# A change to a kernel

A Trainium2 kernel in raw Bass. Each change is traced through the code before it is run; then its result is given, and at the end why.

## The inputs

From the reference program:

~~~python
D_MODEL = 1024
BATCH = 1
SEQ = 256
DEPTH = 1
DEC_BATCH = 8
DEC_SEQ = 16
PAST_LEN = 128
CHUNK = 64
HEAD_DIM = 64
H_A = 8
H_B = 8
D_A = H_A * 2 * HEAD_DIM
D_B = H_B * HEAD_DIM
BAND_CHUNKS = 8
REL_CLIP = 128
Q_BLOCK = 128
SPLITS = [D_A, 2 * D_A, 3 * D_A, 3 * D_A + D_B, 3 * D_A + 2 * D_B, 3 * D_A + 3 * D_B,
          3 * D_A + 3 * D_B + D_MODEL]
N_IN = 3 * D_A + 3 * D_B + 2 * D_MODEL
N_EXPERTS = 64
TOP_K = 8
N_GROUP = 8
TOPK_GROUP = 4
D_EXPERT = 256
ROUTED_SCALE = 2.5
EXPERT_BLOCK = 256
ALPHA = (2 * DEPTH) ** 0.25
BETA = (8 * DEPTH) ** -0.25
LN_EPS = 1e-5
NEG = -1e30
kernel_name = "streaming_diffattn_chunkband_moe_step"
~~~

The reference program's inputs, by name, type and shape:

~~~text
x_prompt: float32 [1, 256, 1024]
x_sample: float32 [8, 16, 1024]
cache_k_diff: float32 [1, 8, 128, 8, 2, 64]
cache_v_diff: float32 [1, 8, 128, 8, 128]
cache_k_band: float32 [1, 8, 128, 8, 64]
cache_v_band: float32 [1, 8, 128, 8, 64]
c_prompt: float32 [1, 1024]
c_sample: float32 [8, 1024]
w_ada: float32 [1, 1024, 6144]
b_ada: float32 [1, 6144]
w_in: float32 [1, 1024, 6656]
b_in: float32 [1, 6656]
lambda_q1: float32 [1, 64]
lambda_k1: float32 [1, 64]
lambda_q2: float32 [1, 64]
lambda_k2: float32 [1, 64]
subln_g: float32 [1, 128]
rel_bias: float32 [1, 8, 257]
p_a: float32 [1, 1024, 1024]
p_b: float32 [1, 512, 1024]
w_out: float32 [1, 1024, 1024]
ln1_g: float32 [1, 1024]
ln1_b: float32 [1, 1024]
w_router: float32 [1, 1024, 64]
e_bias: float32 [1, 64]
w1: float32 [1, 64, 1024, 256]
w3: float32 [1, 64, 1024, 256]
w2: float32 [1, 64, 256, 1024]
ws1: float32 [1, 1024, 256]
ws3: float32 [1, 1024, 256]
ws2: float32 [1, 256, 1024]
ln2_g: float32 [1, 1024]
ln2_b: float32 [1, 1024]
~~~

## The kernel

This version passes the check below. Parts that the changes do not touch are left out, as marked.

~~~python
from contextlib import ExitStack
import concourse.bass as bass
import concourse.mybir as mybir
import numpy as np
ALU = mybir.AluOpType
ACT = mybir.ActivationFunctionType
AX = mybir.AxisListType
F32 = mybir.dt.float32
F16 = mybir.dt.float16
I32 = mybir.dt.int32
U32 = mybir.dt.uint32
F32R = mybir.dt.float32r
P = 128
D = 1024
KD = D // P
SEQ, NSEQ, NF, PAST = 256, 8, 16, 128
NC = 1 + NSEQ
NT = 3
TOK = NT * P
CHUNK = 64
HD = 64
HA = HB = 8
DA, DB = HA * 2 * HD, HB * HD
NU = 12
CLIP = 128
N_IN = 3 * DA + 3 * DB + 2 * D
CW = 512
E, TOPK, NG, TOPG, F = 64, 8, 8, 4, 256
# ... lines 29 to 31 left out
XB = E + (TOK * TOPK - E * (BASE + 1)) // SLOTS
NBLK = PAIRS + XB
# ... lines 34 to 37 left out
SM = HD ** -0.5
# ... lines 39 to 63 left out
def make_link(eng, sem):
    count = [0]
    def link(ins):
        count[0] += 1
        ins.then_inc(sem, 1)
        eng.wait_ge(sem, count[0])
# ... lines 70 to 73 left out
def condition_and_project(nc, t, constants):
    PS = t.PS
    with ExitStack() as ctx:
        sb = lambda n, s, d=F32: ctx.enter_context(nc.sbuf_tensor(n, s, d))
        sem = t.phase_semaphore
        NM = 2 * D // CW
        ORDER = (2, 0, 3, 1)
        spare = t.alibi_p[:, :, :].rearrange("p h x -> p (h x)")
        mod_T = spare[:, 0:NM * P].rearrange("p (c n) -> p c n", c=NM)
        mod_c = spare[:, NM * P:2 * NM * P].rearrange("p (c n) -> p c n", c=NM)
        c_rows = spare[0:NC, 2 * NM * P:2 * NM * P + D]
        bias_c = t.obT[:, :, :].rearrange("p k q -> p (k q)")[:, 0:NM * P].rearrange("p (c n) -> p c n", c=NM)
        nT, cT, u_hi, u_lo, w_hi, w_lo = t.hT, t.cT, t.u_hi, t.u_lo, t.w_hi, t.w_lo
        ln = layer_norm_state(t, sb, sem, "_1")
        c_in, bias_in, x_in = sem("c_in"), sem("bias_in"), [sem(f"x_in{n}") for n in range(NT)]
        ada_in = [sem(f"ada_in{i}") for i in range(2 * NM)]
        flat = [x[:, :, :].rearrange("p a b -> p (a b)") for x in (t.qT, t.kT, t.V)]
        ada = [x[:, 4 * CW * h:4 * CW * h + 4 * CW] for x in flat for h in range(2)]
        ada += [x[:, :, :].rearrange("p a b -> p (a b)")[:, 0:4 * CW] for x in (t.oaT, t.band_p)]
        ada = [x.rearrange("p (k n) -> p k n", k=4) for x in ada]
        silu_done, ct_mm, ct_zero, ct_done = sem("silu_done"), sem("ct_mm"), sem("ct_zero"), sem("ct_done")
        n_done, nt_mm, nt_ev = sem("n_done"), sem("nt_mm"), sem("nt_ev")
        ada_mm, ada_ev, modt_mm, modt_ev = sem("ada_mm"), sem("ada_ev"), sem("modt_mm"), sem("modt_ev")
        u_done, ut_hi, ut_lo = sem("u_done"), sem("ut_hi"), sem("ut_lo")
        cond_step = sem("cond_dve")
        keys = t.X[:, :, :].rearrange("p n d -> p (n d)").rearrange("p (a n d) -> p a n d", a=2, n=NT)
        b_col = sb("b_col", [P, NU])
        lent = t.hT[:, :, :].rearrange("p k q -> p (k q)")
        b_row = lent[:, 0:2 * CW].rearrange("p (i n) -> p i n", i=2)
        gate = lent[:, 2 * CW:4 * CW].rearrange("p (i n) -> p i n", i=2)
        b_q = lent[:, 4 * CW:4 * CW + 2 * P].rearrange("p (i n) -> p i n", i=2)
        mod_q = lent[:, 5 * CW:5 * CW + 2 * P].rearrange("p (i n) -> p i n", i=2)
        win_in = [sem(f"win_in{i}") for i in range(2)]
        wada = (t.oaT[:, :, :].rearrange("p k q -> p (k q)").rearrange("p (k n) -> p k n", n=CW),
                t.obT[:, :, :].rearrange("p k q -> p (k q)")[:, 0:2 * CW].rearrange("p (k n) -> p k n", n=CW))
        A0, NA = 2 * D // CW, 4 * D // CW
# ... lines 110 to 116 stand in the diff
        z_mm, z_ev_act, z_ev_dve = sem("z_mm"), sem("z_ev_act"), sem("z_ev_dve")
        kt_mm, kt_ev, v_out = sem("kt_mm"), sem("kt_ev"), sem("v_out")
        k_out = [sem(f"k_out{i}") for i in range(2)]
        NCH = N_IN // CW
        RC = [c for c in range(NCH) if c not in QC]
        KEYS = list(KC)
        FLIPS = 6
        jobs = [(c, i) for c in range(NCH) for i in range(4 if c in QC else NT)]
        of_chunk = [[n for n, j in enumerate(jobs) if j[0] == c] for c in range(NCH)]
        act_jobs = [n for n, (c, _) in enumerate(jobs) if c in QC]
        dve_jobs = [n for n, (c, _) in enumerate(jobs) if c not in QC]
        block = ctx.enter_context(nc.Block())
        def half_used(eng, i):
            if i % 2:
                eng.wait_ge(z_mm, of_chunk[i // 2][-1] + 1)
            else:
                eng.wait_ge(half0_mm, i // 2 + 1)
        @block.sync
        def _(sp):
            def load_w(i):
                if i < 2 * NCH:
                    if i >= 2:
                        sp.wait_ge(lo_done, i - 1)
                    sp.dma_start(t.raw[:, i % 2], half_of(t.w_in, i)).then_inc(win_in[i % 2], 16)
            def load_ada(idx):
                for h in range(2):
                    sp.dma_start(ada[2 * idx + h], half_of(t.w_ada, 2 * ORDER[idx] + h)).then_inc(ada_in[2 * idx + h], 16)
            def load_late_ada(c):
                if c:
# ... lines 146 to 164 left out
            with nc.allow_non_contiguous_dma(reason="128 x 12 bias values, one column each"):
                for u0, c0, n in ((0, 0, 8), (8, 3 * DA, 4)):
                    sp.dma_start(b_col[:, u0:u0 + n], t.b_in[0, c0:c0 + P * n].rearrange("(u p) -> p u", p=P)).then_inc(bin_in, 16)
# ... lines 168 to 172 left out
            for c in range(1, NCH):
                if c == 2:
                    constants.sync_late(sp, t.band_p)
# ... lines 176 to 214 left out
        def _(pe):
# ... lines 216 to 226 left out
            def turn_mod(idx):
# ... lines 228 to 230 left out
                pe.transpose(PS[:, 6 + idx % 2, 0:P], mod_c[:, idx], t.ident[:, :]).then_inc(modt_mm, 1)
            def transpose_keys(c):
                for i in range(NT):
# ... lines 234 to 237 left out
                    for m in range(4):
                        mm = pe.transpose(PS[:, 6 + n % 2, P * m:P * m + P], keys[:, KEYS.index(c) % 2, i, P * m:P * m + P], t.ident[:, :])
                    mm.then_inc(kt_mm, 1)
            def project(n, h):
                c, i = jobs[n]
                g = 2 * c + h
                if n >= 5 and h == 0:
                    o = n - 5
                    if o in act_jobs:
                        pe.wait_ge(z_ev_act, act_jobs.index(o) + 1)
                    else:
                        pe.wait_ge(z_ev_dve, dve_jobs.index(o) + 1)
                for k in range(4):
                    K = 4 * h + k
                    for part, (u_part, w_part) in enumerate(((0, 0), (0, 1), (1, 0))):
                        w = w_lo[:, g % 2, k] if w_part else w_hi[:, g % 2, k]
                        start, stop = K + part == 0, K == KD - 1 and part == 2
                        if c in QC:
                            u = u_lo[:, :, K] if u_part else u_hi[:, K].rearrange("p (n q) -> p n q", n=NT)
                            mm = pe.matmul(PS[:, n % 5, 0:TOK].rearrange("p (n q) -> p n q", n=NT), w[:, P * i:P * i + P], u, start=start, stop=stop)
# ... lines 258 to 266 left out
            for k in range(KD):
                mm = pe.transpose(PS[:, 0, NC * k:NC * k + NC], c_rows[:, P * k:P * k + P], t.ident[0:NC, 0:NC])
            mm.then_inc(ct_mm, 1)
            pe.wait_ge(ct_done, 1)
            for n in range(6):
# ... lines 272 to 275 left out
                for k in range(4):
                    mm = pe.transpose(PS[:, n % 4, P * k:P * k + P], t.X[:, tile, P * (4 * half + k):P * (4 * half + k) + P], t.ident[:, :])
# ... lines 278 to 292 left out
            for c in range(NCH):
# ... lines 294 to 299 left out
                if c == FLIPS:
                    pe.wait_ge(kt_ev, 2 * NT)
                    constants.tensor(pe, t.band_p)
# ... lines 303 to 314 left out
        def _(act):
            k_done = [0]
            def hi_part(i):
                if i < 2 * NCH:
                    act.wait_ge(win_in[i % 2], 16 * (i // 2 + 1))
                    if i >= 2:
                        half_used(act, i - 2)
                    act.copy(w_hi[:, i % 2].rearrange("p k n -> p (k n)"), t.raw[:, i % 2].rearrange("p k n -> p (k n)")).then_inc(hi_done, 1)
            def turn_keys(c):
                for i in range(NT):
                    k_done[0] += 1
                    act.wait_ge(kt_mm, k_done[0])
                    u0 = KC[c] // P
                    act.copy(t.kT[:, u0:u0 + 4, P * i:P * i + P],
                             PS[:, 6 + (k_done[0] - 1) % 2].rearrange("p (u q) -> p u q", u=4)).then_inc(kt_ev, 1)
            for n in range(2):
                act.dma_start(t.X[:, n], t.x_prompt[0, P * n:P * n + P]).then_inc(x_in[n], 16)
            act.dma_start(t.X[:, 2], t.x_sample.rearrange("b s d -> (b s) d")).then_inc(x_in[2], 16)
            act.wait_ge(c_in, 32)
            act.activation(c_rows[:, :], c_rows[:, :], ACT.Silu).then_inc(silu_done, 1)
            for j in range(4):
                src = t.b_ada.rearrange("l (c j n) -> l j c n", j=4, n=P)[:, j, 0:NM]
                act.dma_start(bias_c[32 * j:32 * j + 32], src.to_broadcast([32, NM, P])).then_inc(bias_in, 16)
            for n in range(6):
                tile, half = n // 2, n % 2
                act.wait_ge(nt_mm, n + 1)
                act.copy(nT[:, 4 * half:4 * half + 4, P * tile:P * tile + P],
                         PS[:, n % 4].rearrange("p (k q) -> p k q", k=4)).then_inc(nt_ev, 1)
            for half in range(2):
                hi_part(half)
# ... lines 345 to 363 stand in the diff
                        act.activation(gate[:, m % 2], gate[:, m % 2], ACT.Sigmoid).then_inc(g_sig, 1)
                        act.wait_ge(g_sig, m + 1)
                        act.dma_start(t.gates[c - GC[0], P * i:P * i + P], gate[:, m % 2]).then_inc(g_out[m % 2], 16)
                if c - 1 in KC:
                    turn_keys(c - 1)
            for i in range(2):
                act.wait_ge(g_out[i], 16 * NT * len(GC) // 2)
        @block.vector
        def _(dve):
            link = make_link(dve, cond_step)
            def lo_part(i):
                if i < 2 * NCH:
                    dve.wait_ge(hi_done, i + 1)
                    dve.tensor_tensor(w_lo[:, i % 2], t.raw[:, i % 2], w_hi[:, i % 2].bitcast(F32), ALU.subtract).then_inc(lo_done, 1)
            def mod_rows(idx):
                dve.wait_ge(ada_mm, idx + 1)
                dve.tensor_tensor(mod_c[:, idx], PS[:, 4 + idx % 2, 0:P], bias_c[:, ORDER[idx]], ALU.add).then_inc(ada_ev, 1)
            def mod_columns(idx):
                dve.wait_ge(modt_mm, idx + 1)
                dve.tensor_scalar(mod_T[:, idx], PS[:, 6 + idx % 2, 0:P], 0.0 if idx % 2 else 1.0, None, ALU.add).then_inc(modt_ev, 1)
                dve.wait_ge(modt_ev, idx + 1)
            def modulate(half):
                ks = slice(4 * half, 4 * half + 4)
                samples = nT[:, ks, 2 * P:3 * P].rearrange("p k (b q) -> p k b q", q=NF)
                each = [mod_T[:, 2 * half + i].rearrange("p (j r) -> p j r", j=4)[:, :, 1:NC].unsqueeze(3).to_broadcast([P, 4, NSEQ, NF])
                        for i in range(2)]
                link(dve.tensor_tensor(samples, samples, each[0], ALU.mult))
                dve.tensor_tensor(samples, samples, each[1], ALU.add)
                for j in range(4):
                    prompt = nT[:, 4 * half + j, 0:2 * P]
                    ins = dve.tensor_scalar(prompt, prompt, mod_T[:, 2 * half, 32 * j:32 * j + 1],
                                            mod_T[:, 2 * half + 1, 32 * j:32 * j + 1], ALU.mult, ALU.add)
                    if j % 2:
                        ins.then_inc(u_done, 1)
                for m in range(2 * half, 2 * half + 2):
                    dve.wait_ge(ut_hi, m + 1)
                    by_tile = lambda x: x[:, 2 * m:2 * m + 2].rearrange("p k (n q) -> p n k q", n=NT)
                    dve.tensor_tensor(u_lo[:, :, 2 * m:2 * m + 2], by_tile(nT), by_tile(u_hi).bitcast(F32), ALU.subtract).then_inc(ut_lo, 1)
            def late_mod(c):
                if c < NA:
                    dve.wait_ge(ada2_mm, c + 1)
                    if c >= 2:
                        dve.wait_ge(mod_out[c % 2], 64 * (c // 2))
                    dve.tensor_tensor(mod_q[:, c % 2], PS[:, 5, 0:P], b_q[:, c % 2], ALU.add).then_inc(ada2_ev, 1)
            dve.memset(cT[:, :, :], 0.0).then_inc(ct_zero, 1)
            dve.wait_ge(ct_zero, 1)
            dve.wait_ge(ct_mm, 1)
            dve.tensor_copy(cT[:, :, 0:NC], PS[:, 0, 0:KD * NC].rearrange("p (k r) -> p k r", k=KD)).then_inc(ct_done, 1)
            for n in range(NT):
                dve.wait_ge(x_in[n], 16)
                layer_norm(dve, link, ln, t.X[:, n], t.X[:, n])
                dve.sem_inc(n_done, 1)
            dve.wait_ge(bias_in, 64)
            dve.wait_ge(nt_ev, 6)
            for half in range(2):
                mod_rows(2 * half)
                lo_part(half)
                mod_columns(2 * half)
                mod_rows(2 * half + 1)
                mod_columns(2 * half + 1)
                modulate(half)
            for c in range(NCH):
                if c:
# ... lines 427 to 432 stand in the diff
                if c == FLIPS:
                    constants.vector_late(dve)
                if c in QC:
                    continue
                b = RC.index(c)
                dve.wait_ge(brow_in[b % 2], 16 * (b // 2 + 1))
                if c == KEYS[0]:
                    dve.wait_ge(constants.rev_out, 16)
                for n in of_chunk[c]:
                    i = jobs[n][1]
                    dve.wait_ge(z_mm, n + 1)
                    if c in GC:
                        m = NT * (c - GC[0]) + i
                        if m >= 2:
                            dve.wait_ge(g_out[m % 2], 16 * (m // 2))
                        dve.tensor_tensor(gate[:, m % 2], PS[:, n % 5], b_row[:, b % 2], ALU.add).then_inc(g_add, 1)
                        dve.wait_ge(g_add, m + 1)
                        dve.sem_inc(z_ev_dve, 1)
                        continue
                    if c == KEYS[2] and i == 0:
                        dve.wait_ge(k_out[0], 48)
                    dst = keys[:, KEYS.index(c) % 2, i] if c in KC else t.V[:, i, VC[c]:VC[c] + CW]
                    dve.tensor_tensor(dst, PS[:, n % 5], b_row[:, b % 2], ALU.add).then_inc(z_ev_dve, 1)
def attention_constants(t, sb, sb_early):
    sem = t.phase_semaphore
    NR = 3 * CLIP
    fall_s = sb("fall_s", [P, PAST + NF])
    flip, flip16 = sb("flip", [P, P]), sb("flip16", [P, P])
# ... lines 461 to 475 left out
    PS = t.PS
# ... lines 477 to 508 left out
    def scalar(act):
        act.wait_ge(lamd_done, 1)
        act.activation(lame[:, :], lamd[:, :], ACT.Exp).then_inc(lame_done, 1)
    def vector_early(dve):
        link = make_link(dve, dve_step)
# ... lines 514 to 516 left out
        dve.tensor_reduce(lamd[:, :], lamp[:, :, :], AX.X, ALU.add).then_inc(lamd_done, 1)
# ... lines 518 to 521 left out
        dve.tensor_copy(flip[:, :], t.ident[:, ::-1])
        dve.tensor_copy(flip16[:, :].rearrange("p (h q) -> p h q", q=NF),
                        t.ident[:, :].rearrange("p (h q) -> p h q", q=NF)[:, :, ::-1]).then_inc(flip_done, 1)
# ... lines 525 to 528 left out
        for h in range(HA):
            dve.tensor_scalar(t.alibi_p[:, h], df[:, :], -2.0 ** -(h + 1), None, ALU.mult)
# ... lines 531 to 538 left out
        for g in range(2):
            dve.tensor_scalar(t.sbias[:, g], xn[:, :], slope[:, g:g + 1], None, ALU.mult)
# ... lines 541 to 543 left out
        idv = t.ident[:, :].rearrange("p (i j q) -> p i j q", i=4, j=2)
# ... lines 545 to 548 left out
    def vector_late(dve):
        for n in range(5):
            dve.wait_ge(flip_mm, n + 1)
            if n < 4:
                ins = dve.tensor_copy(t.band_p[:, 2 * n:2 * n + 2].rearrange("p h x -> p (h x)"), PS[:, 6 + n % 2])
            else:
                ins = dve.tensor_copy(t.sbias[:, 2], PS[:, 6, 0:PAST + NF])
            ins.then_inc(flip_ev, 1)
        dve.wait_ge(flip_ev, 5)
        dve.memset(t.band_p[0:CHUNK, :, 192:256], -1e30)
# ... lines 559 to 567 left out
def attention_prompt(nc, t):
    PS = t.PS
    GR = [(tile, g) for tile in range(2) for g in range(6)]
    with ExitStack() as ctx:
        sb = lambda n, s, d=F32: ctx.enter_context(nc.sbuf_tensor(n, s, d))
        sem = t.phase_semaphore
        L = sb("L", [P, 2, 2, 2, 256])
        mx = sb("mx", [P, 2, 4])
        lsum = sb("lsum", [P, 2, 4])
        A = sb("A", [P, 2, 4, 256])
        AT = sb("AT", [P, 2, 8, P])
        O = sb("O", [P, 2, DA])
        OBt = sb("OBt", [P, 2, DB])
        sq = sb("sq", [P, DA])
        ss = sb("ss", [P, HA])
        sc_mm, lg_done, exp_done, a_done = sem("sc_mm"), sem("lg_done"), sem("exp_done"), sem("a_done")
        at_mm, at_ev, pv_mm, o_done, o_norm, ot_mm, ot_ev = (sem(x) for x in
            ("at_mm", "at_ev", "pv_mm", "o_done", "o_norm", "ot_mm", "ot_ev"))
        dve_step = sem("prompt_dve")
        ms_done, rms_done = sem("ms_done"), sem("rms_done")
        block = ctx.enter_context(nc.Block())
        def heads(g, j, hh):
            return (slice(64 * j, 64 * j + 64), 2 * g + hh)
        @block.sync
        def _(sp):
            for b in range(2):
                load_key_cache(sp, t, b)
        @block.gpsimd
        def _(pool):
            for tile in range(2):
                pool.wait_ge(ms_done, tile + 1)
                pool.tensor_tensor(ss[:, :], ss[:, :], t.power[:, 0:HA], ALU.pow).then_inc(rms_done, 1)
        nmat = lambda tile, g: (2 if g < 4 else 4) * (tile + 1)
        @block.tensor
        def _(pe):
# ... lines 603 to 615 stand in the diff
                pe.wait_ge(a_done, n + 1)
                if n >= 1:
                    pe.wait_ge(at_ev, n)
                for m in range(nmat(tile, g)):
                    hd, st = m // (tile + 1), m % (tile + 1)
                    mm = pe.transpose(PS[:, 2 + m // 4, P * (m % 4):P * (m % 4) + P], A[:, n % 2, hd, P * st:P * st + P], t.ident[:, :])
                mm.then_inc(at_mm, 1)
            def values(n):
                tile, g = GR[n]
                pe.wait_ge(at_ev, n + 1)
                if n >= 1:
                    pe.wait_ge(o_done, n)
                for hd in range(2 if g < 4 else 4):
                    for st in range(tile + 1):
                        if g < 4:
                            v = t.V[:, st, P * (2 * g + hd):P * (2 * g + hd) + P]
                            o = PS[:, 4, P * hd:P * hd + P]
                        else:
                            h = 4 * (g - 4) + hd
                            v = t.V[:, st, DA + HD * h:DA + HD * h + HD]
                            o = PS[:, 4, HD * hd:HD * hd + HD]
                        mm = pe.matmul(o, AT[:, n % 2, hd * (tile + 1) + st], v, start=st == 0, stop=st == tile)
                mm.then_inc(pv_mm, 1)
            def turn_out(tile):
                for n, b in enumerate((0, 1, 2) if tile == 0 else (2, 0, 1)):
                    if b == 2:
                        pe.wait_ge(o_done, 6 * tile + 6)
                    else:
                        pe.wait_ge(o_norm, tile + 1)
                    if tile == 0 and n:
                        pe.wait_ge(ot_ev, n)
                    if tile == 1 and n == 0:
                        pe.wait_ge(ot_ev, 3)
                    for m in range(4):
                        src = O[:, tile, P * (4 * b + m):P * (4 * b + m) + P] if b < 2 else OBt[:, tile, P * m:P * m + P]
                        mm = pe.transpose(PS[:, 5 + n * tile, P * m:P * m + P], src, t.ident[:, :])
                    mm.then_inc(ot_mm, 1)
            scores(0)
            for n in range(len(GR) + 2):
                if n + 1 < len(GR):
                    scores(n + 1)
                if 1 <= n <= len(GR):
                    turn(n - 1)
                if n >= 2:
                    values(n - 2)
                if n == 12:
                    turn_out(0)
            turn_out(1)
        @block.vector
        def _(dve):
# ... lines 666 to 682 stand in the diff
                S = P * (tile + 1)
                dve.wait_ge(exp_done, n + 1)
                link(dve.reciprocal(lsum[:, n % 2], lsum[:, n % 2]))
                if n >= 2:
                    dve.wait_ge(at_mm, n - 1)
                if g < 4:
                    link(dve.tensor_scalar(lsum[:, n % 2, 2:4], lsum[:, n % 2, 2:4], t.neg_lam[:, 0:1], None, ALU.mult))
                    for hh in range(2):
                        link(dve.tensor_scalar(A[:, n % 2, hh, 0:S], L[:, n % 2, 0, hh, 0:S], lsum[:, n % 2, hh:hh + 1], None, ALU.mult))
                        ins = dve.scalar_tensor_tensor(A[:, n % 2, hh, 0:S], L[:, n % 2, 1, hh, 0:S], lsum[:, n % 2, 2 + hh:3 + hh],
                                                       A[:, n % 2, hh, 0:S], ALU.mult, ALU.add)
                        if hh == 0:
                            link(ins)
                else:
                    for m in range(4):
                        ins = dve.tensor_scalar(A[:, n % 2, m, 0:S], L[:, n % 2, m % 2, m // 2, 0:S],
                                                lsum[:, n % 2, 2 * (m % 2) + m // 2:2 * (m % 2) + m // 2 + 1], None, ALU.mult)
                ins.then_inc(a_done, 1)
            def squares(tile):
                dve.wait_ge(o_done, 6 * tile + 4)
                link(dve.tensor_tensor(sq[:, :], O[:, tile], O[:, tile], ALU.mult))
                link(dve.tensor_reduce(ss[:, :], sq[:, :].rearrange("p (h e) -> p h e", h=HA), AX.X, ALU.add))
                dve.tensor_scalar(ss[:, :], ss[:, :], 1.0 / P, EPS, ALU.mult, ALU.add).then_inc(ms_done, 1)
            def normalise(tile):
                dve.wait_ge(rms_done, tile + 1)
                o3 = O[:, tile].rearrange("p (h e) -> p h e", h=HA)
                link(dve.tensor_tensor(o3, o3, ss[:, :].unsqueeze(2).to_broadcast([P, HA, P]), ALU.mult))
                dve.wait_ge(o_done, 6 * tile + 6)
                dve.tensor_tensor(o3, o3, t.sub_g[:, :].unsqueeze(1).to_broadcast([P, HA, P]), ALU.mult).then_inc(o_norm, 1)
            for n in range(len(GR) + 1):
                if n < len(GR):
                    logits(n)
                if n >= 1:
                    weights(n - 1)
                if n == 8:
                    squares(0)
                if n == 10:
                    normalise(0)
            squares(1)
            normalise(1)
        @block.scalar
        def _(act):
            def out_turned(tile):
                for n, b in enumerate((0, 1, 2) if tile == 0 else (2, 0, 1)):
                    act.wait_ge(ot_mm, 3 * tile + n + 1)
                    dst = t.oaT[:, 4 * b:4 * b + 4] if b < 2 else t.obT[:, :]
                    act.copy(dst[:, :, P * tile:P * tile + P], PS[:, 5 + n * tile].rearrange("p (k q) -> p k q", k=4)).then_inc(ot_ev, 1)
            for n in range(len(GR) + 2):
                if n < len(GR):
# ... lines 732 to 741 stand in the diff
                    tile, g = GR[n - 1]
                    act.wait_ge(at_mm, n)
                    if n >= 3:
                        act.wait_ge(pv_mm, n - 2)
                    m = nmat(tile, g)
                    act.copy(AT[:, (n - 1) % 2, 0:m].rearrange("p m q -> p (m q)"),
                             PS[:, 2:4].rearrange("p b x -> p (b x)")[:, 0:P * m]).then_inc(at_ev, 1)
                if n >= 2:
                    tile, g = GR[n - 2]
                    act.wait_ge(pv_mm, n - 1)
                    dst = O[:, tile, 256 * g:256 * g + 256] if g < 4 else OBt[:, tile, 256 * (g - 4):256 * (g - 4) + 256]
                    act.copy(dst, PS[:, 4, 0:256]).then_inc(o_done, 1)
                if n == 12:
                    out_turned(0)
            out_turned(1)
def attention_sample(nc, t):
    PS = t.PS
    SW = PAST + NF
    with ExitStack() as ctx:
        sb = lambda n, s, d=F32: ctx.enter_context(nc.sbuf_tensor(n, s, d))
        sem = t.phase_semaphore
        kc, kcache_in = t.kc, t.kcache_in
        vc = sb("vc", [P, 2, NU, P])
        kcT = sb("kcT", [P, NU, P])
        qbd = sb("qbd", [P, 2, NU, 32])
        Ls = sb("Ls", [P, 2, 3, SW])
        Pn = sb("Pn", [P, 2, 3, P])
        mxs = sb("mxs", [P, 2, 3])
# ... lines 770 to 801 left out
        def _(pe):
            def turn_cache(b, groups=range(3)):
                pe.wait_ge(kcache_in[b % 2], 32 * (b // 2 + 1))
                for g in groups:
# ... lines 806 to 808 left out
                    for i in range(4):
                        mm = pe.transpose(PS[:, n % 2, P * i:P * i + P], kc[:, b % 2, 4 * g + i], t.ident[:, :])
                    mm.then_inc(kct_mm, 1)
            def scores(b):
# ... lines 813 to 816 left out
                for g in range(3):
                    for i in range(4):
                        u = 4 * g + i
                        rows = slice(32 * i, 32 * i + 32)
                        pe.matmul(PS[rows, 2 + 4 * (b % 2), SW * g:SW * g + PAST], qbd[:, b % 2, u], kcT[:, u], start=True, stop=True)
                        mm = pe.matmul(PS[rows, 2 + 4 * (b % 2), SW * g + PAST:SW * g + SW], qbd[:, b % 2, u],
                                       t.kT[:, u, 256 + NF * b:256 + NF * b + NF], start=True, stop=True)
                mm.then_inc(ssc_mm, 1)
            def turn_p(b):
# ... lines 826 to 828 left out
                for m in range(6):
                    src = Ls[:, b % 2, m // 2, 0:PAST] if m % 2 == 0 else Pn[:, b % 2, m // 2]
                    mm = pe.transpose(PS[:, 3 + m // 4, P * (m % 4):P * (m % 4) + P], src, t.ident[:, :])
# ... lines 832 to 857 left out
            for n in range(2):
                for i in range(4):
                    mm = pe.transpose(PS[:, n, P * i:P * i + P], Os[:, 2, 4 * n + i], t.ident[:, :])
# ... lines 861 to 868 left out
            for n in range(2):
                for i in range(4):
                    mm = pe.transpose(PS[:, n, P * i:P * i + P], On[:, 4 * n + i], t.ident[:, :])
                mm.then_inc(sot_mm, 1)
        @block.scalar
        def _(act):
# ... lines 875 to 881 left out
            def exponents(b):
                act.wait_ge(slg_done, b + 1)
                for g in range(3):
                    r = Ls[:, b % 2, g]
                    ins = act.activation(r, r, ACT.Exp, bias=mxs[:, b % 2, g:g + 1], accum_out=sums[:, b % 2, g:g + 1])
                ins.then_inc(sexp_done, 1)
# ... lines 888 to 899 left out
            for n in range(2):
                act.wait_ge(sot_mm, n + 1)
                ob = t.obT[:, :, 256 + 64 * n:320 + 64 * n].rearrange("p i (b q) -> p b i q", q=NF)
                src = PS[:, n].rearrange("p (b i j q) -> p b i j q", b=4, i=4, j=2)
                for b in range(4):
                    for j in range(2):
                        rows = slice(64 * j, 64 * j + 64)
                        ins = act.copy(ob[rows, b], src[rows, b, :, j])
                ins.then_inc(sot_ev, 1)
            for n in range(2):
                act.wait_ge(join_mm, n + 1)
                act.copy(On[:, 4 * n:4 * n + 4].rearrange("p b e -> p (b e)"), PS[:, 2 + n]).then_inc(join_ev, 1)
            for n in range(2):
                act.wait_ge(sot_mm, 3 + n)
                act.copy(t.oaT[:, :, 256 + 64 * n:320 + 64 * n].rearrange("p u (b q) -> p u b q", q=NF),
                         PS[:, n].rearrange("p (b u q) -> p u b q", b=4, u=HA))
        @block.vector
        def _(dve):
            link = make_link(dve, dve_step)
            link(dve.memset(qbd[:, :, :, :], 0.0))
            link(dve.memset(Pn[:, :, :, :], 0.0))
            def queries(b):
                if b >= 2:
                    dve.wait_ge(ssc_mm, b - 1)
                for j in range(2):
                    rows = slice(64 * j, 64 * j + 64)
                    ins = dve.tensor_copy(qbd[rows, b % 2, :, NF * j:NF * j + NF], t.qT[rows, :, 256 + NF * b:256 + NF * b + NF])
                ins.then_inc(q_done, 1)
            def logits(b):
                r = Ls[:, b % 2]
                dve.wait_ge(ssc_mm, b + 1)
# ... lines 931 to 938 stand in the diff
            queries(1)
            logits(0)
            for b in range(NSEQ):
                dve.wait_ge(sexp_done, b + 1)
                dve.tensor_copy(Pn[:, b % 2, :, NF * b:NF * b + NF], Ls[:, b % 2, :, PAST:SW]).then_inc(pn_done, 1)
                link(dve.reciprocal(sums[:, b % 2], sums[:, b % 2]))
                if b + 1 < NSEQ:
                    logits(b + 1)
                if b + 2 < NSEQ:
                    queries(b + 2)
                dve.wait_ge(spv_mm, b + 1)
                dve.tensor_tensor(Os[:, :, b], PS[:, 5, 0:3 * P].rearrange("p (g e) -> p g e", g=3),
                                  sums[:, b % 2].unsqueeze(2).to_broadcast([P, 3, P]), ALU.mult).then_inc(os_done, 1)
            dve.wait_ge(join_ev, 2)
            link(dve.tensor_tensor(sqs[:, :, :], On[:, :, :], On[:, :, :], ALU.mult))
            link(dve.tensor_reduce(sss[:, :], sqs[:, :, :], AX.X, ALU.add))
            dve.tensor_scalar(sss[:, :], sss[:, :], 1.0 / P, EPS, ALU.mult, ALU.add).then_inc(sms_done, 1)
            dve.wait_ge(srms_done, 1)
            link(dve.tensor_tensor(On[:, :, :], On[:, :, :], sss[:, :].unsqueeze(2).to_broadcast([P, NSEQ, P]), ALU.mult))
            dve.tensor_tensor(On[:, :, :], On[:, :, :], t.sub_g[:, :].unsqueeze(1).to_broadcast([P, NSEQ, P]),
                              ALU.mult).then_inc(on_done, 1)
def projection_out(nc, t):
    PS = t.PS
    with ExitStack() as ctx:
        sb = lambda n, s, d=F32: ctx.enter_context(nc.sbuf_tensor(n, s, d))
        sem = t.phase_semaphore
        M = sb("M", [P, NT, D])
        MT = sb("MT", [P, KD, TOK])
# ... lines 967 to 988 left out
        def _(sp):
# ... lines 990 to 1001 left out
            for n in range(2):
                sp.dma_start(t.X[:, n], t.x_prompt[0, P * n:P * n + P]).then_inc(vec_in, 16)
            sp.dma_start(t.X[:, 2], t.x_sample.rearrange("b s d -> (b s) d")).then_inc(vec_in, 16)
# ... lines 1005 to 1025 left out
        def _(pe):
# ... lines 1027 to 1040 left out
            def turn(n):
                pe.wait_ge(m_ev, NT + 1 + n)
                for half in range(2):
# ... lines 1044 to 1046 left out
                    for k in range(4):
                        mm = pe.transpose(PS[:, 4 + j % 2, P * k:P * k + P], M[:, n, P * (4 * half + k):P * (4 * half + k) + P], t.ident[:, :])
# ... lines 1049 to 1061 left out
            def turn_u2(n):
                pe.wait_ge(u2_done, n + 1)
                for half in range(2):
# ... lines 1065 to 1067 left out
                    for k in range(4):
                        mm = pe.transpose(PS[:, 4 + j % 2, P * k:P * k + P], U2[:, n, P * (4 * half + k):P * (4 * half + k) + P], t.ident[:, :])
# ... lines 1070 to 1119 left out
        def _(dve):
# ... lines 1121 to 1148 left out
            for n in range(NT):
                dve.wait_ge(y_mm, n + 1)
                dve.wait_ge(mt_mm, 2 * n + 2)
                m, x = M[:, n], t.X[:, n]
# ... lines 1153 to 1169 left out
        mm = pe.matmul(t.PS[:, SHARED_B[n]], t.hT[:, k, P * n:P * n + P], t.router.ws13[:, k].rearrange("p j n -> p (j n)"),
                       start=k == 0, stop=k == KD - 1)
# ... lines 1172 to 1196 left out
def routing(nc, t):
    PS = t.PS
    with ExitStack() as ctx:
        sb = lambda n, s, d=F32: ctx.enter_context(nc.sbuf_tensor(n, s, d))
        sem = t.phase_semaphore
# ... lines 1202 to 1214 left out
        ck, rows = sb("ck", [P, NT, TOPK]), sb("rows", [P, NT, TOPK], I32)
        si, ci = sb("si", [P, NT, TOPK], I32), sb("ci", [P, NT, TOPK], I32)
        sf, cf = sb("sf", [P, NT, TOPK]), sb("cf", [P, NT, TOPK])
        SL, CB = sb("SL", [P, 2, TOPK, P]), sb("CB", [P, 2, TOPK, NBLK])
# ... lines 1219 to 1234 left out
        def _(pe):
# ... lines 1236 to 1241 left out
            def shared_down(n):
# ... lines 1243 to 1245 left out
                for j in range(2):
                    mm = pe.transpose(PS[:, 6, P * j:P * j + P], sh_h[:, n, P * j:P * j + P], t.ident[:, :])
# ... lines 1248 to 1274 left out
        def _(act):
# ... lines 1276 to 1280 left out
            for n in range(NT):
# ... lines 1282 to 1286 left out
                for c in range(2):
                    ins = act.copy(t.acc[:, n, CW * c:CW * c + CW], PS[:, 4 + 3 * c])
                ins.then_inc(sy_ev, 1)
        @block.vector
        def _(dve):
# ... lines 1292 to 1297 left out
            def choose(first, last):
# ... lines 1299 to 1302 left out
                for n in range(first, last):
                    for g in range(NG):
                        ins = dve.max(g8[:, n, g], bi[:, n, 8 * g:8 * g + 8])
                link(ins)
# ... lines 1307 to 1314 left out
                link(dve.tensor_reduce(gm[:, tiles], c, AX.X, ALU.add))
                link(dve.tensor_tensor(c, other, mine, ALU.is_gt))
                link(dve.tensor_reduce(gn[:, tiles], c, AX.X, ALU.add))
# ... lines 1318 to 1322 left out
                for n in range(first, last):
                    ins = dve.max(t8[:, n], bi[:, n])
                link(ins)
                for n in range(first, last):
                    ins = dve.max_index(i8[:, n], t8[:, n], bi[:, n])
                link(ins)
                link(dve.tensor_copy(i8f[:, tiles], i8[:, tiles]))
                for n in range(first, last):
                    ins = dve.tensor_tensor(oh[:, n], r.at_place[:, :].unsqueeze(1).to_broadcast([P, TOPK, E]),
                                            i8f[:, n].unsqueeze(2).to_broadcast([P, TOPK, E]), ALU.is_equal)
                link(ins)
                for n in range(first, last):
                    with nc.allow_low_precision("a count of at most one"):
                        dve.tensor_reduce(mask[:, n], oh[:, n].rearrange("p k e -> p e k"), AX.X, ALU.add).then_inc(mask_done, 1)
            def weights():
                dve.wait_ge(r.placed_done, NT)
                for n in range(NT):
                    ins = dve.tensor_tensor(tmp[:, n], oh[:, n], r.sc_placed[:, n].unsqueeze(1).to_broadcast([P, TOPK, E]), ALU.mult)
                link(ins)
                link(dve.tensor_reduce(t.wts[:, :, :].rearrange("p n k -> p (n k)"), tmp.rearrange("p n k e -> p (n k) e"), AX.X, ALU.add))
                link(dve.tensor_reduce(wsum[:, :], t.wts[:, :, :], AX.X, ALU.add))
# ... lines 1344 to 1353 left out
            for m in range(1, (TOK - BASE + SLOTS - 1) // SLOTS):
# ... lines 1355 to 1365 left out
            for n in range(NT):
                ins = dve.tensor_tensor(tmp[:, n], oh[:, n], code[:, n].unsqueeze(1).to_broadcast([P, TOPK, E]), ALU.mult)
            link(ins)
            flat = lambda x: x[:, :, :].rearrange("p n k -> p (n k)")
            link(dve.tensor_reduce(flat(ck), tmp.rearrange("p n k e -> p (n k) e"), AX.X, ALU.add))
            link(dve.tensor_copy(flat(rows), flat(ck)))
            dve.tensor_scalar(flat(si), flat(rows), SLOTS - 1, None, ALU.bitwise_and)
            link(dve.tensor_scalar(flat(ci), flat(rows), 6, None, ALU.logical_shift_right))
            dve.tensor_copy(flat(sf), flat(si))
            link(dve.tensor_copy(flat(cf), flat(ci)))
            for n in range(NT):
# ... lines 1377 to 1380 left out
                for k in range(TOPK):
                    ins = dve.tensor_scalar(CB[:, n % 2, k], io[:, 0:NBLK], cf[:, n, k:k + 1], r.at[:, n, k:k + 1], ALU.is_equal, ALU.mult)
                ins.then_inc(code_done, 1)
# ... lines 1384 to 1394 left out
def experts(nc, t):
    PS = t.PS
    XT_B, UP_B, HT_B, Y_B, XH_B, XY_B = 0, 1, 4, 5, 6, 7
    with ExitStack() as ctx:
        sb = lambda n, s, d=F32: ctx.enter_context(nc.sbuf_tensor(n, s, d))
        sem = t.phase_semaphore
# ... lines 1401 to 1419 left out
        OWN = (2, 2, 3)
# ... lines 1421 to 1451 left out
        def _(sp):
# ... lines 1453 to 1473 left out
            rows = t.y_dram.rearrange("(t k h) d -> t k (h d)", k=TOPK, h=2)
            for n in range(NT):
                for k in (0, 3, 1, 4, 2, 5, 6, 7) if OWN[n] == 3 else (2, 0, 3, 1, 4, 5, 6, 7):
                    sp.dma_start(G[n][:, k], rows[P * n:P * n + P, k]).then_inc(row_in[n][k], 16)
# ... lines 1478 to 1485 left out
        def _(pool):
            def fetch(dst, places, done):
                pool.indirect_dma_start(dst, None, t.h_dram, bass.IndirectOffsetOnAxis(ap=places, axis=0),
                                        bounds_check=TOK - 1, oob_is_err=False).then_inc(done, 16)
# ... lines 1490 to 1499 left out
            def step(g):
# ... lines 1501 to 1506 left out
                pool.indirect_dma_start(t.y_dram, bass.IndirectOffsetOnAxis(ap=dxo[:, 0:1], axis=0), Yo[:, :], None,
                                        bounds_check=TOK * TOPK * 2 - 1, oob_is_err=False).then_inc(o_out, 16)
            def body(n, i, it, fixed):
# ... lines 1510 to 1520 left out
                pool.indirect_dma_start(t.y_dram, bass.IndirectOffsetOnAxis(ap=dx[:, i:i + 1], axis=0), Y[:, i], None,
                                        bounds_check=TOK * TOPK * 2 - 1, oob_is_err=False).then_inc(y_out[i], 16)
# ... lines 1523 to 1537 left out
        def _(pe):
            def turn(n, i, it):
# ... lines 1540 to 1542 left out
                for k in range(KD):
                    mm = pe.transpose(PS[:, XT_B, SLOTS * k:SLOTS * k + SLOTS], XG[:, i, P * k:P * k + P], t.ident[0:SLOTS, 0:SLOTS])
# ... lines 1545 to 1556 left out
            def turn_extra():
                for k in range(KD):
                    mm = pe.transpose(PS[:, 3, SLOTS * k:SLOTS * k + SLOTS], XGo[:, P * k:P * k + P], t.ident[0:SLOTS, 0:SLOTS])
                mm.then_inc(o_xt, 1)
            def extra_block(slot, it):
                def step(g):
# ... lines 1563 to 1573 left out
                    for j in range(2):
                        mm = pe.transpose(PS[:, HT_B, SLOTS * j:SLOTS * j + SLOTS], hido[:, P * j:P * j + P], t.ident[0:SLOTS, 0:SLOTS])
# ... lines 1576 to 1585 left out
            def body(n, i, it, fixed):
# ... lines 1587 to 1595 left out
                for j in range(2):
                    mm = pe.transpose(PS[:, HT_B, SLOTS * j:SLOTS * j + SLOTS], hid[:, i, P * j:P * j + P], t.ident[0:SLOTS, 0:SLOTS])
# ... lines 1598 to 1653 left out
        def _(dve):
# ... lines 1655 to 1682 left out
            for n in range(NT):
                for k in range(OWN[n], TOPK):
                    ins = dve.tensor_scalar(diag[n][:, k - OWN[n]], t.ident[:, :], t.wts[:, n, k:k + 1], None, ALU.mult)
            ins.then_inc(diag_done, 1)
            for n in range(NT):
                a = t.acc[:, n]
                link(dve.tensor_tensor(a, a, vec[:, n // 2], ALU.mult))
                link(dve.scalar_tensor_tensor(a, t.X[:, n], ALPHA, a, ALU.mult, ALU.add))
# ... lines 1691 to 1732 left out
def streaming_layer(nc, a, o):
# ... lines 1734 to 1760 left out
    t.gates = nc.dram_tensor("gates", (len(GC), TOK, CW), F32, kind="Internal").ap()
    t.h_dram = nc.dram_tensor("h_rows", (TOK, D), F32, kind="Internal").ap()
    t.y_dram = nc.dram_tensor("expert_rows", (TOK * TOPK * 2, CW), F32, kind="Internal").ap()
    with ExitStack() as ctx:
        t.PS = ctx.enter_context(nc.psum_tensor("PS", [P, 8, CW], F32))
# ... lines 1766 to 1770 left out
        t.ident = scoped(ctx, "ident", [P, P])
        t.X = scoped(ctx, "X", [P, NT, D])
        t.wr = scoped(ctx, "wr", [P, KD, E])
        t.hT = scoped(ctx, "hT", [P, KD, TOK])
# ... lines 1775 to 1786 left out
        def build_identity(pool):
            pool.memset(t.power[:, :], -0.5)
            pool.memset(t.ident[:, :], 0.0).then_inc(t.ident_done, 1)
            pool.wait_ge(t.ident_done, 1)
            pool.affine_select(out=t.ident[:, :], in_=t.ident[:, :], compare_op=ALU.not_equal, fill=1.0, base=0,
# ... lines 1792 to 1804 left out
        t.oaT = scoped(ctx, "oaT", [P, HA, TOK])
        t.obT = scoped(ctx, "obT", [P, 4, TOK])
        if True:
            with ExitStack() as attention:
                t.qT = scoped(attention, "qT", [P, NU, TOK])
                t.kT = scoped(attention, "kT", [P, NU, TOK])
                t.V = scoped(attention, "V", [P, NT, DA + DB])
                t.alibi_p = scoped(attention, "alibi_p", [P, HA, 256])
                t.band_p = scoped(attention, "band_p", [P, HB, 256])
                t.sbias = scoped(attention, "sbias", [P, 3, PAST + NF])
# ... lines 1815 to 1817 left out
                with ExitStack() as scope:
                    t.raw = scoped(scope, "raw", [P, 2, 4, CW])
                    t.u_hi = scoped(scope, "u_hi", [P, KD, TOK], F32R)
# ... lines 1821 to 1823 left out
                    x_words, taken = t.X[:, :, :].rearrange("p n d -> p (n d)"), [0]
# ... lines 1825 to 1865 left out
~~~

## The check

Each version is built for the chip and then run in the instruction-level simulator with its race detector on. The run must end, and the outputs must be finite and agree with the reference within bounds. A version can fail by a data race, a semaphore race, a deadlock, NaN or inf, wrong values, a read of memory that it has not written, or a refusal by the build. The simulator fills memory that was never written with NaN and refuses most reads of bytes that still belong to an earlier tile. The race detector takes semaphore waits and drains, with what follows from them, as order. Queue order serves between TensorE's matmuls and transposes, except in the row-tile case below; on another engine it does not order a compute instruction's write after an earlier compute instruction's read, whatever the distance. It also counts as data races, when nothing orders them, two engines on one PSUM bank and 32-partition quadrant, reads included; two matmuls from different row tiles of one tiling mode into one bank and quadrant; and two Pool instructions in which different Q7 cores both read or both write the same 16 partitions, the cores being counted from each operand's start partition. A wait on an engine's compute instruction covers its earlier compute instructions. Most reads of SBUF or PSUM bytes last written under another tensor's name are refused, padding included.

## Change 1, to the kernel above

~~~diff
--- before.py
+++ after.py
@@ -110,7 +110,7 @@
         ada2_in, ada2_mm, ada2_ev = sem("ada2_in"), sem("ada2_mm"), sem("ada2_ev")
         mod_out = [sem(f"mod2_out{i}") for i in range(2)]
         brow_in = [sem(f"brow_in{i}") for i in range(2)]
-        bin_in = sem("bin_in")
+        bin_in, bias_scaled = sem("bin_in"), sem("bias_scaled")
         g_add, g_sig = sem("g_add"), sem("g_sig")
         g_out = [sem(f"g_out{i}") for i in range(2)]
         hi_done, lo_done, half0_mm = sem("hi_done"), sem("lo_done"), sem("half0_mm")
@@ -345,19 +345,19 @@
                 for m in range(2 * half, 2 * half + 2):
                     act.wait_ge(u_done, m + 1)
                     act.copy(u_hi[:, 2 * m:2 * m + 2], nT[:, 2 * m:2 * m + 2]).then_inc(ut_hi, 1)
-            act.wait_ge(bin_in, 32)
             for c in range(NCH):
                 if c:
                     hi_part(2 * c + 1)
                 hi_part(2 * c + 2)
                 if c == 0:
                     constants.scalar(act)
+                    act.wait_ge(bias_scaled, 1)
                 for n in of_chunk[c]:
                     i = jobs[n][1]
                     if c in QC:
                         act.wait_ge(z_mm, n + 1)
                         u = QC[c] + i
-                        act.activation(t.qT[:, u], PS[:, n % 5, 0:TOK], ACT.Identity, bias=b_col[:, u:u + 1]).then_inc(z_ev_act, 1)
+                        act.activation(t.qT[:, u], PS[:, n % 5, 0:TOK], ACT.Identity, bias=b_col[:, u:u + 1], scale=SM).then_inc(z_ev_act, 1)
                     if c in GC:
                         m = NT * (c - GC[0]) + i
                         act.wait_ge(g_add, m + 1)
@@ -427,6 +427,8 @@
                     lo_part(2 * c + 1)
                 lo_part(2 * c + 2)
                 if c == 0:
+                    dve.wait_ge(bin_in, 32)
+                    dve.tensor_scalar(b_col[:, :], b_col[:, :], SM, None, ALU.mult).then_inc(bias_scaled, 1)
                     constants.vector_early(dve)
                 else:
                     late_mod(c - 1)
@@ -603,13 +605,16 @@
             def scores(n):
                 tile, g = GR[n]
                 S = P * (tile + 1)
+                x0 = P * (1 - tile)
                 if n >= 2:
-                    pe.wait_ge(lg_done, n - 1)
+                    pe.wait_ge(exp_done, n - 1)
                 for hh in range(2):
                     for j in range(2):
                         rows, u = heads(g, j, hh)
-                        mm = pe.matmul(PS[:, 6 * (n % 2) + j, 256 * hh:256 * hh + S], t.qT[rows, u, P * tile:P * tile + P],
-                                       t.kT[rows, u, 0:S], start=True, stop=True)
+                        scored = PS[:, 6 * (n % 2) + j, 256 * hh:256 * hh + S]
+                        bias = t.alibi_p[:, 2 * g + hh, x0:256] if g < 4 else t.band_p[:, 4 * (g - 4) + 2 * hh + j, x0:256]
+                        pe.matmul(scored, t.ident[:, :], bias, start=True, stop=False)
+                        mm = pe.matmul(scored, t.qT[rows, u, P * tile:P * tile + P], t.kT[rows, u, 0:S], start=False, stop=True)
                 mm.then_inc(sc_mm, 1)
             def turn(n):
                 tile, g = GR[n]
@@ -666,17 +671,12 @@
             link = make_link(dve, dve_step)
             def logits(n):
                 tile, g = GR[n]
-                S, x0 = P * (tile + 1), P * (1 - tile)
+                S = P * (tile + 1)
                 dve.wait_ge(sc_mm, n + 1)
                 if n >= 2:
-                    dve.wait_ge(a_done, n - 1)
-                for j in range(2):
-                    bias = t.alibi_p[:, 2 * g:2 * g + 2, x0:256] if g < 4 else \
-                        t.band_p[:, :, x0:256].rearrange("p (u j) x -> p u j x", j=2)[:, 2 * (g - 4):2 * (g - 4) + 2, j]
-                    ins = dve.scalar_tensor_tensor(L[:, n % 2, j, :, 0:S], PS[:, 6 * (n % 2) + j].rearrange("p (h x) -> p h x", h=2)[:, :, 0:S],
-                                                   SM, bias, ALU.mult, ALU.add)
-                    link(ins)
-                link(dve.tensor_reduce(mx[:, n % 2], L[:, n % 2, :, :, 0:S], AX.X, ALU.max))
+                    dve.wait_ge(exp_done, n - 1)
+                b0 = 6 * (n % 2)
+                link(dve.tensor_reduce(mx[:, n % 2], PS[:, b0:b0 + 2].rearrange("p j (h x) -> p (j h) x", h=2)[:, :, 0:S], AX.X, ALU.max))
                 dve.tensor_scalar(mx[:, n % 2], mx[:, n % 2], -1.0, None, ALU.mult).then_inc(lg_done, 1)
             def weights(n):
                 tile, g = GR[n]
@@ -732,10 +732,12 @@
                     tile, g = GR[n]
                     S = P * (tile + 1)
                     act.wait_ge(lg_done, n + 1)
+                    if n >= 2:
+                        act.wait_ge(a_done, n - 1)
                     for j in range(2):
                         for hh in range(2):
                             r = L[:, n % 2, j, hh, 0:S]
-                            ins = act.activation(r, r, ACT.Exp, bias=mx[:, n % 2, 2 * j + hh:2 * j + hh + 1],
+                            ins = act.activation(r, PS[:, 6 * (n % 2) + j, 256 * hh:256 * hh + S], ACT.Exp, bias=mx[:, n % 2, 2 * j + hh:2 * j + hh + 1],
                                                  accum_out=lsum[:, n % 2, 2 * j + hh:2 * j + hh + 1])
                     ins.then_inc(exp_done, 1)
                 if 1 <= n <= len(GR):
@@ -931,8 +933,8 @@
                 if b >= 2:
                     dve.wait_ge(pt_mm, b - 1)
                     link(dve.memset(Pn[:, b % 2, :, NF * (b - 2):NF * (b - 2) + NF], 0.0))
-                link(dve.scalar_tensor_tensor(r.rearrange("p g s -> p (g s)"), PS[:, 2 + 4 * (b % 2), 0:3 * SW], SM,
-                                              t.sbias[:, :, :].rearrange("p g s -> p (g s)"), ALU.mult, ALU.add))
+                link(dve.tensor_tensor(r.rearrange("p g s -> p (g s)"), PS[:, 2 + 4 * (b % 2), 0:3 * SW],
+                                       t.sbias[:, :, :].rearrange("p g s -> p (g s)"), ALU.add))
                 link(dve.tensor_reduce(mxs[:, b % 2], r, AX.X, ALU.max))
                 dve.tensor_scalar(mxs[:, b % 2], mxs[:, b % 2], -1.0, None, ALU.mult).then_inc(slg_done, 1)
             queries(0)
~~~

### Trace

1. The hunks, in order.
- Semaphores: `bias_scaled` is added beside `bin_in`.
- ACT, projection: `wait_ge(bin_in, 32)` goes; `wait_ge(bias_scaled, 1)` comes at c == 0; the Identity into `t.qT` gains `scale=SM`.
- DVE, projection: at c == 0 it waits on `bin_in` and multiplies `b_col` in place by SM.
- PE `scores`: waits on `exp_done` instead of `lg_done`; an identity matmul puts the bias in the bank, then the q·k matmul has start=False. Banks 0,1 (even n) and 6,7 (odd n).
- DVE `logits`: two `scalar_tensor_tensor` into L go, with the `a_done` wait; the max reads PSUM directly.
- ACT exp: new `a_done` wait, reads PSUM, writes L.
- Sample logits: `scalar_tensor_tensor` with SM becomes `tensor_tensor` add.

2. Arithmetic of the scaling. ScalarE computes func(scale*in + bias), as the Trainium skill's ScalarE page gives it. The result is SM*z + SM*b, since `b_col` was multiplied by SM = 0.125, a power of two. The printed readers of `t.qT` are prompt `scores` and sample `queries`; both lose their later SM. Columns 0:8 and 8:12 of `b_col` come from two DMAs, 32 in all, so all 12 columns are written before the DVE reads them. K and V use `b_row`, which is untouched.

3. Can the new waits deadlock? At c = 0 ACT runs `hi_part(2)`, which needs `half0_mm` 1, from first halves of jobs 0..3. Those have n < 5, so no eviction wait. DVE runs `lo_part(2)` (hi_done 3), waits `bin_in` 32, scales, and enters `vector_early`, which posts `lamd_done`. ACT's `constants.scalar` waits for `lamd_done`, then for `bias_scaled`, already posted earlier on DVE. Could SP issue the bias DMAs too late? In the old code ACT needed `bin_in` before `hi_part(2)`, so SP's issue could not depend on anything later than that; the new wait is later. There is no cycle.

4. Order on `b_col`: DMA -> `bin_in` -> DVE in-place multiply -> `bias_scaled` -> ACT. ACT gets the DMA's completion through DVE. Each semaphore has one wait value, met only by its full count. The first printed instruction of `vector_early` does not touch `b_col`.

5. PSUM group rules. For one n the order is hh=0,j=0; hh=0,j=1; hh=1,j=0; hh=1,j=1, each a bias matmul (start) followed directly by q·k (no start). In bank 0 the start at hh=1 clears the bits of the whole bank, columns 0:S included. Does that hurt hh=0? Its accumulation is already finished, and the PSUM page says only bits are cleared, not data. Each group's second matmul finds its own bits set over 128 partitions and S columns, and adds.

6. Shapes. `t.ident` [128,128] and bias [128,S]: tile 0 gives x0=128, S=128; tile 1 gives x0=0, S=256. ident.T @ bias = bias, with query on the partition. S is at most 256 of 512 columns. Band index: the old view gives 2*(2(g-4)+h)+j = 4(g-4)+2h+j, equal to the new one. Alibi index 2g+hh is shared by both j, as before. The printed mask value -1e30 is finite; 0 * -1e30 is zero, so no NaN spreads across partitions. Lines making the rest of the mask are left out, though the old code read the same elements on all partitions.

7. Do row tiles collide? q·k has K=64 on rows 0-63 (j=0) or 64-127 (j=1); j=0 writes bank 6*(n%2), j=1 the next bank. The two 64-row tiles therefore never meet in a bank. The identity matmul uses all 128 rows and shares a bank with a 64-row matmul. That is another tiling mode, while the stated fault is two row tiles of one mode; the TensorE page says matmuls start and complete in program order. The full-array tile is not a sibling of the half tile. Some residue stays, since the detector's treatment of mixed modes is described only in words.

8. PSUM reuse. `scores(2)` waits `exp_done` 1: exp(0) has read banks 0,1, and exp(0) itself followed lg_done 1, which follows the DVE reduce linked before it. `scores(11)` waits exp_done 10, exp(9) being the last reader of banks 6,7. While ACT reads pair n, DVE and PE may work on pair n+1, in other banks. Transposes and values use 2, 3, 4. `turn_out(0)` stays in bank 5. `turn_out(1)` writes 5, 6, 7, and its first wait, o_done 12, is posted by ACT after exp(11), so ACT's new reads of 6,7 are over.

9. SBUF reuse. The removed `a_done` wait guarded L and lsum. ACT now writes both: at n=2 it waits a_done 1, i.e. weights(0), whose last instruction carries the increment and covers the earlier ones. mx[n%2]: DVE's reduce at n=2 waits exp_done 1, so exp(0) has read its bias. Its negation still follows a `link`. At n=11: exp_done 10, a_done 10, matching exp(9) and weights(9). weights(n) still waits exp_done n+1 before reading L.

10. Deadlock in the prompt loop, middle trip n=5. PE `scores(6)` needs exp_done 5 = exp(4), ACT's trip 4. To reach it ACT must finish trip 3: at_mm 3 (turn(2)) and pv_mm 2 (values(1)). PE did turn(3) and values(2) in its trip 4. exp(4) needs logits(4) and a_done 3 = weights(2), which DVE runs in trip 3 before logits(4). logits(4) needs sc_mm 5, from `scores(4)` in PE's trip 3, and exp_done 3. All point backward. At the end, PE trips 11, 12 and 13 issue no scores, and the last in DVE's loop is weights(11) in trip 12. The cycle does not form.

11. Operand legality. The reduce input: `PS[:, b0:b0+2]` as "p (j h) x" merges, since j step 512 = 2*256; four rows of S give [P,4], order 2j+h, as the ACT bias reads. One PSUM input on VectorE is allowed, several banks in one read too. ACT reads PSUM and writes SBUF. Sample: `tensor_tensor` with one PSUM and one SBUF input, 3*SW = 432 columns, one bank.

12. Who writes the biases before PE reads them? alibi_p and band_p are finished in the projection phase; `scores(0)` has no wait, nor has it for `t.kT` and `t.qT`, written by ACT there. The order thus rests on the end of that phase's Block, which already orders ACT's writes before PE, and V's DVE writes before PE's `values`. DVE's `memset(t.band_p...)` falls under the same boundary.

13. Weighing: no fault is found. The riskiest new access is the start=False q·k matmul onto the identity matmul's bank, full array against half row tile; in-order TensorE completion and one bank per j close it. Next is ACT overwriting L and lsum, closed by `act.wait_ge(a_done, n - 1)`. The forecast is that the version passes.

Verdict before the run: it passes the check (chance of passing: 86 in 100).

### Result

The version passed the check. It also gave the right result on a Trainium2 chip.

## Why change 1 passed

A near version deadlocked:

~~~text
DeadlockException: Deadlock detected!
simulate(): machine quiescent with 52 timeline(s) still parked — deadlock:
  core 0 I-1926: parked on SemWait { wait: SyncWait { sync_type: semaphore, id: 162, ant_name: Some("bias_scaled"), wait_mode: sem_ge_imm, wait_value: Some(1), wait_reg: None }, receive_overhead_ns: 4 }
  core 0 I-2182: parked on SemWait { wait: SyncWait { sync_type: semaphore, id: 167, ant_name: Some("hi_done"), wait_mode: sem_ge_imm, wait_value: Some(3), wait_reg: None }, receive_overhead_ns: 7 }
[cut]
~~~

From that version to this one:

~~~diff
--- before.py
+++ after.py
@@ -346,5 +346,4 @@
                     act.wait_ge(u_done, m + 1)
                     act.copy(u_hi[:, 2 * m:2 * m + 2], nT[:, 2 * m:2 * m + 2]).then_inc(ut_hi, 1)
-            act.wait_ge(bias_scaled, 1)
             for c in range(NCH):
                 if c:
@@ -353,4 +352,5 @@
                 if c == 0:
                     constants.scalar(act)
+                    act.wait_ge(bias_scaled, 1)
                 for n in of_chunk[c]:
                     i = jobs[n][1]
@@ -609,13 +609,11 @@
                 if n >= 2:
                     pe.wait_ge(exp_done, n - 1)
-                for j in range(2):
-                    bias = t.alibi_p[:, 2 * g:2 * g + 2, x0:256] if g < 4 else \
-                        t.band_p[:, :, x0:256].rearrange("p (u j) x -> p u j x", j=2)[:, 2 * (g - 4):2 * (g - 4) + 2, j]
-                    pe.matmul(PS[:, 6 * (n % 2) + j].rearrange("p (h x) -> p h x", h=2)[:, :, 0:S], t.ident[:, :], bias, start=True, stop=False)
                 for hh in range(2):
                     for j in range(2):
                         rows, u = heads(g, j, hh)
-                        mm = pe.matmul(PS[:, 6 * (n % 2) + j, 256 * hh:256 * hh + S], t.qT[rows, u, P * tile:P * tile + P],
-                                       t.kT[rows, u, 0:S], start=False, stop=True)
+                        scored = PS[:, 6 * (n % 2) + j, 256 * hh:256 * hh + S]
+                        bias = t.alibi_p[:, 2 * g + hh, x0:256] if g < 4 else t.band_p[:, 4 * (g - 4) + 2 * hh + j, x0:256]
+                        pe.matmul(scored, t.ident[:, :], bias, start=True, stop=False)
+                        mm = pe.matmul(scored, t.qT[rows, u, P * tile:P * tile + P], t.kT[rows, u, 0:S], start=False, stop=True)
                 mm.then_inc(sc_mm, 1)
             def turn(n):
~~~

The easiest place to break is the new handshake at the start of the projection loop. DVE posts `bias_scaled` only after `lo_part(2)`, which does `dve.wait_ge(hi_done, i + 1)`, here `hi_done` 3. ACT posts the third `hi_done` in `hi_part(2 * c + 2)` at c == 0. In this version `act.wait_ge(bias_scaled, 1)` stands after that call and after `constants.scalar(act)`, so ACT's increment comes first.

The near version put the same wait before `for c in range(NCH):`. ACT then parked on `bias_scaled` >= 1 (I-1926) with only two `hi_done` increments issued, while another instruction parked on `hi_done` >= 3 (I-2182). The message names no engines; the code matches these two waits to ACT and to DVE's `lo_part(2)`. The deciding rule comes from the code: a wait must not precede, on its own queue, the increment that its signaller needs.

In `scores` each bias matmul with start=True is followed at once by its q·k matmul with start=False. By the Trainium skill's PSUM page a later start in the bank clears bits, not data, so finished halves survive. The near version also ordered these matmuls differently, but its deadlock says nothing about that form: not run to a result.

The trace in hindsight. The forecast was right. Step 3 decided it: it ran `hi_part(2)`, `lo_part(2)` with `hi_done` 3, the multiply and `bias_scaled` in order, and found no cycle. It covered the same handshake that deadlocked in the near version, where the wait stood before the loop, though step 13 ranked the matmul pair as riskier. Step 7 left open how the detector treats a full-array matmul beside a half row tile in one bank; the pass settles it for this order on one queue, and the chip run gave the right result. Step 12 rested on the end of the projection phase's Block, whose surroundings are left out. Step 6 rested partly on left-out mask lines, and step 3's `half0_mm` source also stands in left-out lines.

To carry over. When one engine's work moves to another behind a new semaphore, list what the signalling engine waits for before it posts, and check that the waiting engine issues those increments ahead of the new wait, counting the first loop trip by hand.
